# A change to a kernel

A Trainium2 kernel in raw Bass. Each change is traced through the code before it is run; then its result is given, and at the end why.

## The inputs

From the reference program:

~~~python
D_MODEL = 1024
BATCH = 1
SEQ = 256
DEPTH = 2
D_FF = 2816
CONV_K = 4
SSM_EXPAND = 2
SSM_INNER = SSM_EXPAND * D_MODEL
SSM_HEAD_DIM = 64
SSM_HEADS = SSM_INNER // SSM_HEAD_DIM
SSM_GROUPS = 4
SSM_STATE = 128
SSM_CONV_DIM = SSM_INNER + 2 * SSM_GROUPS * SSM_STATE
SSM_CHUNK = 128
DN_HEADS = 8
DN_HEAD_K = 128
DN_HEAD_V = 128
DN_K_DIM = DN_HEADS * DN_HEAD_K
DN_V_DIM = DN_HEADS * DN_HEAD_V
DN_CONV_DIM = 2 * DN_K_DIM + DN_V_DIM
DN_CHUNK = 64
IN_SPLIT_SIZES = (SSM_INNER, SSM_CONV_DIM, SSM_HEADS,
                  DN_CONV_DIM, DN_V_DIM, DN_HEADS, DN_HEADS,
                  D_MODEL, D_MODEL)
IN_DIM = sum(IN_SPLIT_SIZES)
EPS = 1e-6
CHUNK = 64
RET_HEADS = 4
RET_QK_DIM = 256
RET_V_DIM = 512
RET_QK_W = RET_HEADS * RET_QK_DIM
RET_V_W = RET_HEADS * RET_V_DIM
ROPE_THETA = 10000.0
CONV_CH = D_MODEL
CONV_WIDTH = 31
MEM_LEN = 256
X_HEADS = 4
X_HEAD_DIM = D_MODEL // X_HEADS
FFN_DIM = 2816
FFN_CONV_WIDTH = 3
IN_W = sum(IN_SPLITS)
RMS_EPS = 1e-6
def setup_inputs(seed=0):
    out = dict(first_inputs(seed))
    for name, value in second_inputs(seed + 1).items():
        if name != "x":
            out[name + "_2"] = value
    return out
def setup_inputs(seed=0):
    import zlib
    import numpy as np
    out = dict(_drawn_inputs(seed))
    spreads = {}
    factors = {'ssm_norm': 2.739,
     'dn_norm': 4.633,
     'ffn2_norm': 3.786,
     'b_gate_2': 8.0,
     'ret_gn_g_2': 6.023,
     'conv_ln_g_2': 5.057,
     'conv_ln_b_2': 5.543,
     'b_conv_out_2': 3.311,
     'norm_xattn_g_2': 8.0,
     'norm_mem_g_2': 8.0,
     'norm_ffn_g_2': 2.771,
     'ffn_dw_b_2': 4.072,
     'norm_final_g_2': 2.834}
    for name, (base, spread) in spreads.items():
        noise = np.random.default_rng([zlib.crc32(name.encode()), seed]).standard_normal(out[name].shape)
        drawn = base * np.exp(spread * noise) if base else spread * noise
        out[name] = __import__('jax').numpy.asarray(drawn.astype(out[name].dtype))
    for name, factor in factors.items():
        out[name] = (out[name] * factor).astype(out[name].dtype)
    return out
~~~

## The kernel

This version passes the check below. Parts that the changes do not touch are left out, as marked.

~~~python
from contextlib import ExitStack
from itertools import islice
import numpy as np
import concourse.bass as bass
from concourse import mybir
F32 = mybir.dt.float32
I32 = mybir.dt.int32
BF16 = mybir.dt.bfloat16
ACT = mybir.ActivationFunctionType
ALU = mybir.AluOpType
AX = mybir.AxisListType
P = 128
# ... lines 13 to 16 left out
DEPTH = 2
# ... lines 18 to 23 left out
BANK = 512
# ... lines 25 to 79 left out
def many(L, name, n, reader, first=0):
# ... lines 81 to 86 left out
class Sems:
    def __init__(self, ctx, nc):
        self.nc, self.all = nc, []
        def sem(name):
            self.all.append(ctx.enter_context(nc.semaphore(name)))
            return self.all[-1]
        self.w_loaded = [sem(f"w_loaded{i}") for i in range(RING)]
        self.w_used = sem("w_used")
# ... lines 95 to 112 left out
        self.rstd_ready = sem("rstd_ready")
# ... lines 114 to 130 left out
        self.dt_ready = sem("dt_ready")
        self.split_ready = sem("split_ready")
        self.scales_ready = sem("scales_ready")
        self.decay_ready = sem("decay_ready")
        self.mix_ready = sem("mix_ready")
        self.y_gated = sem("y_gated")
        self.squares_ready = sem("squares_ready")
        self.rnorm_ready = sem("rnorm_ready")
        self.normed = sem("normed")
        self.o_squared = sem("o_squared")
        self.beta_scaled = sem("beta_scaled")
        self.eg_ready = sem("eg_ready")
        self.masked_ready = sem("masked_ready")
        self.merge_ready = sem("merge_ready")
        self.o_gated = sem("o_gated")
        self.diag_ready = sem("diag_ready")
        self.diag_turned = sem("diag_turned")
        self.tanh_ready = sem("tanh_ready")
        self.gates_ready = sem("gates_ready")
        self.v_ready = sem("v_ready")
        self.zd_gated = sem("zd_gated")
        self.beta_stored = sem("beta_stored")
        self.beta_loaded = sem("beta_loaded")
        self.blocks_stored = sem("blocks_stored")
        self.blocks_loaded = sem("blocks_loaded")
        self.base_solved = sem("base_solved")
        self.base_stored = sem("base_stored")
        self.base_loaded = sem("base_loaded")
        self.diag_loaded = sem("diag_loaded")
        self.rotated = sem("rotated")
        self.c_normed = sem("c_normed")
        self.max_ready = sem("max_ready")
        self.probs_ready = sem("probs_ready")
        self.gate_ready = sem("gate_ready")
        self.taps_done = sem("taps_done")
        self.v_centred = sem("v_centred")
        self.squares_summed = sem("squares_summed")
        self.mem_squared = sem("mem_squared")
        self.mem_rstd = sem("mem_rstd")
        self.mem_ready = sem("mem_ready")
        self.angles_ready = sem("angles_ready")
# ... lines 172 to 177 stand in the diff
        self.hid_ready = sem("hid_ready")
        self.part_copied = sem("part_copied")
        self.h_added = sem("h_added")
    def clear(self):
        first, n = self.all[0].num, len(self.all)
        assert [s.num for s in self.all] == list(range(first, first + n))
        self.nc.gpsimd.sem_clear(range(first, first + n))
        self.nc.all_engine_barrier()
BY_SEVEN = (2, 5, 6, 9, 10)
Z_SEVEN = (1, 2, 3, 5, 6, 7)
PER1 = {"z_gated": len(Z_SEVEN), "opened": 2 + len(BY_SEVEN), "silu_ready": 2 * KF, "conv_done": 24, "features_ready": 12, "qkv_tanh": 12, "qkv_ready": 12, "z_tanh": 8, "gates_ready": 7, "base_solved": 1, "zd_gated": 4,
        "y_summed": 4, "small_by_dve": 4, "small_by_act": 5, "dt_ready": 1, "split_ready": 1,
        "scales_ready": 4, "decay_ready": 20, "mix_ready": 16, "y_gated": 16, "squares_ready": 12, "rnorm_ready": 6, "o_squared": 4, "beta_scaled": 1,
        "normed": 8, "eg_ready": 4, "masked_ready": 4, "merge_ready": 4, "o_gated": 4, "diag_ready": 1, "diag_turned": 1}
PER2 = {"silu_ready": KF, "conv_done": 1, "features_ready": 8, "small_by_dve": 1, "squares_ready": 5, "rnorm_ready": 5,
        "normed": 4, "merge_ready": 4, "tanh_ready": 8, "gates_ready": 8, "v_ready": 8, "rotated": 8, "c_normed": 8, "max_ready": 4, "probs_ready": 8,
        "gate_ready": KF, "taps_done": KF, "mem_ready": 8, "v_centred": 8, "squares_summed": 6}
def upto(L, name, n):
    return sum((PER1 if i < DEPTH else PER2).get(name, 0) for i in range(L)) + n
class Seen(dict):
    def up(self, name):
        self[name] = self.get(name, 0) + 1
        return self[name]
    def check(self, L):
        for name, n in self.items():
            if name in PER1 or name in PER2:
                assert n == upto(L + 1, name, 0), (L, name, n, upto(L + 1, name, 0))
class Lane:
    def __init__(self, e, sems, banks):
        self.e, self.sems, self.banks, self.seen = e, sems, banks, Seen()
class Tensor:
    def __init__(self, e, sems, banks, ring, xT, ones, sums, raw):
        self.e, self.sems, self.banks, self.ring, self.xT, self.ones, self.sums = e, sems, banks, ring, xT, ones, sums
        self.raw = raw
        self.whole = self.held = None
        self.used, self.next_bulk, self.next_chain = 0, 0, 0
        self.fresh = False
    def open_bulk(self, *key):
        j = BULK.at[key]
        assert j == self.next_bulk, (key, BULK.order[self.next_bulk])
        self.next_bulk += 1
# ... lines 219 to 253 left out
    def mm(self, out, lhsT, rhs, start, stop):
        ins = self.e.matmul(out, lhsT, rhs, start=start, stop=stop)
        if self.fresh:
            ins.then_inc(self.sems.w_used, 1)
# ... lines 258 to 283 left out
    def seven(self, sums, f, at, X, Y, acts, first, last, ready=None, new=False, by_token=False):
        e, sems = self.e, self.sems
# ... lines 286 to 297 left out
        def summed(n):
            e.wait_ge(sems.sum_by_pool if f in BY_POOL else sems.sum_by_dve, 4 * SUMMED[f] + n)
# ... lines 300 to 323 left out
    def opening(self, outs, done, n, again=False):
        e, sems = self.e, self.sems
# ... lines 326 to 330 left out
        for at, (m, k) in enumerate(order):
# ... lines 332 to 341 left out
    def by_seven(self, L, name, n, sums, norm=None, by_token=False, opens=True):
        e, sems = self.e, self.sems
# ... lines 344 to 350 left out
        for i in range(n) if isinstance(n, int) else n:
            X, Y = self.open_bulk(L, name, (i, 0)), self.open_bulk(L, name, (i, 1))
            if opens and norm is not None and i < OPENING[norm]:
# ... lines 354 to 357 left out
            new = norm is not None and i == (OPENING[norm] if opens else 0)
            self.seven(sums, FAST_FROM[L, name] + i, range(GROUPS), X, Y, lambda what, g: where[what](g), True, True,
                       ready if new else None, new, by_token)
    def feed_out(self, L, name, feed_name, hid):
        e, sems, th = self.e, self.sems, self.sums.th
        r = feed(L, feed_name)
        group = 0
        for j in range(PAIRS):
            X, Y = self.open_bulk(L, name, (j, 0)), self.open_bulk(L, name, (j, 1))
            k = 0
            while k < HALF:
# ... lines 369 to 380 left out
                self.seven(self.sums, FAST_FROM[L, name] + chunk, range(at, at + count), X, Y, lambda what, g: where[what](g),
# ... lines 382 to 385 left out
        e, sems = self.e, self.sems
# ... lines 387 to 395 left out
    def plain_and_seven(self, L, name, acts, sums, ready):
        e, sems = self.e, self.sems
# ... lines 398 to 411 left out
        for i in range(1, PAIRS):
            X, Y = self.open_bulk(L, name, (i, 0)), self.open_bulk(L, name, (i, 1))
            self.seven(sums, FAST_FROM[L, name] + i, range(GROUPS), X, Y, lambda what, g: where[what](g), True, True,
# ... lines 415 to 419 left out
def stream(e, sems, parts, ring, before):
    c = 0
    for dram, n in parts:
        for i in range(n):
            before(c)
            if c >= RING:
                e.wait_ge(sems.w_used, c - RING + 1)
# ... lines 427 to 433 left out
def bulk_jobs():
    spec = []
    for L in range(DEPTH):
# ... lines 437 to 445 left out
    for L in range(DEPTH, 2 * DEPTH):
        spec += both(L, "c_in", 8) + both(L, "q", 4) + both(L, "k", 4) + both(L, "v", 8)
# ... lines 448 to 454 left out
def chain_jobs():
    ss = lambda n: [(("ss", n), "act")]
    spec = ss(0)
    for L in range(DEPTH):
# ... lines 459 to 482 left out
        if L == DEPTH - 1:
# ... lines 484 to 486 left out
    for L in range(DEPTH, 2 * DEPTH):
# ... lines 488 to 492 left out
        spec += many(L, "var", 4, "act") + [((L, "c_mean", 0), "dve"), ((L, "c_var", 0), "act")]
        spec += ss(3 * L + 2)
        spec += many(L, "xs", 4, "act") + many(L, "pt", 3, "act") + many(L, "xo", 2, "act")
        spec += many(L, "pt", 1, "act", 3) + many(L, "xo", 2, "act", 2)
        spec += ss(3 * L + 3) + ss(3 * L + 4)
    return spec
BULK = Jobs(bulk_jobs(), (0, 1, 2, 3))
CHAIN = Jobs(chain_jobs(), (4, 5, 6, 7))
CHUNKS1 = 33 + 12 + 12 + 8 + 4 + 4 + 4 + 8 + 4 + 4 + 33
CHUNKS2 = 8 + 4 + 4 + 8 + 8 + 8 + 4 + 4 + 8 + 4 + 4 + 4 + 4 + 33
FEEDS = ["ffn1", "ffn2"] * DEPTH + ["up"] * DEPTH
FAST, FAST_FROM, TOKENS_FROM, PARTS_FROM = [], {}, {}, {}
def loads(c):
    return c // RING + (c % RING > 0)
def multiply_fast(L, name, at, chunks, parts, tokens, state=[0, 0], opening=0):
    FAST_FROM[L, name] = len(FAST) - opening
    FAST.extend(range(at + opening, at + chunks) if isinstance(chunks, int) else [at + i for i in chunks])
    PARTS_FROM[L, name], state[0] = state[0] - opening, state[0] + parts - opening
    if tokens:
        TOKENS_FROM[L, name], state[1] = state[1], state[1] + 4
for _L in range(DEPTH):
    multiply_fast(_L, "ffn1", _L * CHUNKS1, KF, KF, True, opening=1 + (_L == 0))
    multiply_fast(_L, "down1", _L * CHUNKS1 + KF, KF // 2, PAIRS, False)
    multiply_fast(_L, "xbc_7", _L * CHUNKS1 + 33, BY_SEVEN, len(BY_SEVEN), True)
    multiply_fast(_L, "z_7", _L * CHUNKS1 + 45, Z_SEVEN, len(Z_SEVEN), False)
    multiply_fast(_L, "z_d", _L * CHUNKS1 + 65, 4, 4, False)
    multiply_fast(_L, "gate_s", _L * CHUNKS1 + 69, 3, 3, False)
    multiply_fast(_L, "branch_d", (_L + 1) * CHUNKS1 - 33 - 2 * PAIRS, PAIRS, PAIRS, True, opening=1)
    multiply_fast(_L, "w_out", (_L + 1) * CHUNKS1 - 33 - PAIRS, PAIRS, PAIRS, True, opening=1)
    multiply_fast(_L, "ffn2", (_L + 1) * CHUNKS1 - 33, KF, KF, True, opening=1)
    multiply_fast(_L, "down2", (_L + 1) * CHUNKS1 - KF // 2, KF // 2, PAIRS, False)
for _L in range(DEPTH, 2 * DEPTH):
    _at = DEPTH * CHUNKS1 + (_L - DEPTH) * CHUNKS2
    multiply_fast(_L, "c_in", _at, 8, 8, True, opening=1 + (_L == DEPTH))
    multiply_fast(_L, "q", _at + 8, 4, 4, False)
    multiply_fast(_L, "k", _at + 12, 4, 4, False)
    multiply_fast(_L, "v", _at + 16, 8, 8, False)
    multiply_fast(_L, "g", _at + 24, 8, 8, False)
    multiply_fast(_L, "gates", _at + 32, 8, 8, False)
    multiply_fast(_L, "conv_out", _at + CHUNKS2 - 33 - 4 * PAIRS, PAIRS, PAIRS, True, opening=1)
    multiply_fast(_L, "mix_out", _at + CHUNKS2 - 33 - 3 * PAIRS, PAIRS, PAIRS, True, opening=1)
    multiply_fast(_L, "qx", _at + CHUNKS2 - 33 - 2 * PAIRS, X_HEADS, X_HEADS, True, opening=1)
# ... lines 535 to 540 stand in the diff
    return 2 * L + (name == "ffn2") if L < DEPTH else DEPTH + L
class Seven:
    def __init__(self, arena, s, tx, c, th=None):
        tiles = lambda at, n: arena[:, at:at + n * P].rearrange("p (t n) -> p t n", n=P)
        self.s = arena[:, s:s + 2 * 4 * GROUPS * P].rearrange("p (s i n) -> p s i n", s=2, i=4)
        self.tx = [tiles(tx + i * GROUPS * P, GROUPS) for i in range(4)]
        n = 2 * S + P if th is None else 3 * S + P
        c = arena[:, c:c + 2 * n].rearrange("p (s n) -> p s n", s=2)
        self.c, self.part = c[:, :, 0:2 * S].rearrange("p s (i n) -> p s i n", i=2), c[:, :, 2 * S:2 * S + P]
        if th is not None:
            self.high = c[:, :, 2 * S + P:]
            self.th = [tiles(th + i * HALF * P, HALF) for i in range(4)]
FAST_AT = 16384
TX_AT = FAST_AT + 2 * 4 * GROUPS * P
TH_AT = TX_AT + 4 * GROUPS * P
C_AT = TH_AT + 4 * HALF * P
assert C_AT + 2 * (3 * S + P) <= 30448
class First:
    def __init__(self, arena, small):
        self.at = 0
        self.arena = arena
        take = self.take
        self.qkv = take(24 * S).rearrange("p (t n) -> p t n", n=S)
        self.xbc = take(24 * S).rearrange("p (t n) -> p t n", n=S)
        self.z_s = take(16 * S).rearrange("p (t n) -> p t n", n=S)
        self.z_d = take(8 * S).rearrange("p (t n) -> p t n", n=S)
        self.gate_s = take(8 * S).rearrange("p (t n) -> p t n", n=S)
        self.gate_d = take(8 * S).rearrange("p (t n) -> p t n", n=S)
        top = self.at
        self.hid = arena[:, 0:KF * S].rearrange("p (t n) -> p t n", n=S)
        self.silu = arena[:, KF * S:(KF + 3) * S].rearrange("p (t n) -> p t n", n=S)
        self.pad = take(2 * 2 * 260).rearrange("p (s t n) -> p s t n", s=2, t=2)
        tmp = take(12 * NT * NSM)
        self.tmp = tmp.rearrange("p (i t n) -> p i t n", t=NT, n=NSM)
        self.split = tmp[:, 8 * NT * NSM:8 * NT * NSM + NT * 3 * SPREAD].rearrange("p (t i n) -> p t i n", t=NT, i=3)
        sums_at = self.at
        self.xdt = take(NT * 2048).rearrange("p (t n) -> p t n", t=NT)
        self.cbm = take(4 * 384).rearrange("p (g n) -> p g n", g=4)
        self.seg = take(3 * 768).rearrange("p (s h n) -> p s h n", s=3, h=2)
        self.seven_x = Seven(arena, sums_at, sums_at + 4096, sums_at + 6144)
        assert sums_at + 6144 + 2 * (2 * S + P) <= self.at
        self.seven_xbc = Seven(arena, 40 * S + 24 * S, 40 * S + 40 * S, sums_at + 4096)
# ... lines 583 to 585 left out
        self.seven_x.tx = self.seven_xbc.tx
        self.sq_s = take(4 * S).rearrange("p (t n) -> p t n", n=S)
        self.rn_s = take(4 * S).rearrange("p (t n) -> p t n", n=S)
        pairs = lambda: take(2 * BANK).rearrange("p (s t n) -> p s t n", s=2, t=2)
# ... lines 590 to 622 left out
        self.mtmp = arena[:, top:top + 2 * BANK].rearrange("p (s t n) -> p s t n", s=2, t=2)
# ... lines 624 to 651 left out
def norm_by_act(a, m, n, gain=None):
    e, sems, seen, bk = a.e, a.sems, a.seen, a.banks
# ... lines 654 to 679 left out
    e.activation(m.rstd, m.rstd, ACT.Exp, scale=-0.5).then_inc(sems.rstd_ready, 1)
    e.wait_ge(sems.rstd_ready, seen.up("rstd_ready"))
def norm_by_dve(v, m, n, gain):
    e, sems = v.e, v.sems
    e.wait_ge(sems.rstd_ready, n + 1)
    for k in range(KD):
        e.scalar_tensor_tensor(m.xT[:, k, :], m.hT[:, k, :], gain[:, k:k + 1], m.rstd, ALU.mult, ALU.mult).then_inc(sems.x_ready, 1)
def closing_by_dve(v, m, n, gain):
    e, sems = v.e, v.sems
    e.wait_ge(sems.rstd_ready, n + 1)
# ... lines 690 to 693 left out
for _L in range(DEPTH):
    VERSION |= {3 * _L + 1: (_L, "down1"), 3 * _L + 2: (_L, "w_out"), 3 * _L + 3: (_L, "down2")}
for _L in range(DEPTH, 2 * DEPTH):
    VERSION |= {3 * _L + 2: (_L, "mix_out"), 3 * _L + 3: (_L, "xo_out"), 3 * _L + 4: (_L, "down")}
LATE = {n: 2 if n in VERSION else 1 for n in range(CLOSE2 + 1)}
SUM_AT = {n: 9 if LATE[n] == 2 else 4 for n in range(CLOSE2)}
OPENING = {n: 1 + (n in (0, CLOSE1 + 1)) for n in range(CLOSE2)}
LATE[CLOSE1 + 1], SUM_AT[CLOSE1 + 1] = LATE[CLOSE1], SUM_AT[CLOSE1]
ADDED = {n: i + 1 for i, n in enumerate(sorted(VERSION))}
ADDS, _n = {}, 0
for _v in sorted(VERSION):
    _n -= 0 if VERSION[_v][1] in DOWN else 2
    ADDS[_v] = _n
    _n += KD
def residual_by_dve(v, m, seven, L, name, n, scale, ring):
    e, sems, seen, bk = v.e, v.sems, v.seen, v.banks
    total = m.xT[:, 0, :]
    for j in range(PAIRS):
        if j:
            if j + 1 < PAIRS:
                weights_by_dve(v, seven, ring, FAST_FROM[L, name] + j + 1)
# ... lines 715 to 727 left out
                if k > 1:
                    e.wait_ge(sems.dve_step, seen["dve_step"])
                ins = e.tensor_tensor(total, total, m.xT[:, k, :], ALU.add)
                if k < KD - 3:
                    ins.then_inc(sems.dve_step, 1)
                    seen.up("dve_step")
                else:
                    ins.then_inc(sems.squares_added, 1)
def part_by_act(a, seven, L, name, i, before=None):
    e, sems = a.e, a.sems
    e.wait_ge(sems.bulk_done, BULK.filled(L, name, (i, 0)))
    if i >= 2:
        e.wait_ge(sems.bulk_read_dve, BULK.read(L, name, (i - 2, 1)))
    elif before:
        e.wait_ge(sems.bulk_read_dve, BULK.read(L, *before))
    e.activation(seven.part[:, i % 2], a.banks[BULK.bank(L, name, (i, 0))][:, 0:P], ACT.Copy).then_inc(sems.part_copied, 1)
def opened_by_dve(v, m, L, name, low, high, i=0, rstd=None):
    e, sems, bk = v.e, v.sems, v.banks
    for dst, key in zip((low, high), ((i, 0), (i, 1))):
        e.wait_ge(sems.bulk_done, BULK.filled(L, name, key))
        e.tensor_tensor(dst, bk[BULK.bank(L, name, key)][:, 0:S], m.rstd if rstd is None else rstd, ALU.mult).then_inc(sems.bulk_read_dve, 1)
def pair_opened_by_dve(v, m, L, name, i, dst):
    e, sems, bk = v.e, v.sems, v.banks
    e.wait_ge(sems.bulk_done, BULK.filled(L, name, i))
    e.tensor_tensor(dst, bk[BULK.bank(L, name, i)].rearrange("p (t n) -> p t n", n=S),
                    m.rstd.unsqueeze(1).to_broadcast([P, 2, S]), ALU.mult).then_inc(sems.bulk_read_dve, 1)
def ffn_by_act(a, L, job, m):
    e, sems, seen = a.e, a.sems, a.seen
    r = feed(L, job)
    n = 3 * L + 2 * (job == "ffn2")
    for i in range(KF):
        if i >= OPENING[n]:
            part_by_act(a, m.seven, L, job, i)
        e.wait_ge(sems.bulk_read_dve, BULK.read(L, job, (i, 1)))
        if i >= 3:
            e.wait_ge(sems.hid_ready, KF * r + i - 2)
        e.activation(m.silu[:, i % 3, :], m.seven.c[:, i % 2, 0, :], ACT.Silu).then_inc(sems.silu_ready, 1)
        seen.up("silu_ready")
def weights_by_dve(v, seven, ring, f):
    e, sems, c = v.e, v.sems, FAST[f]
    w = ring[:, c % RING, :].rearrange("p (i n) -> p i n", i=4)
    s = seven.s[:, f % 2]
# ... lines 770 to 778 stand in the diff
def weights_by_pool(g, seven, ring, f):
    e, sems, c = g.e, g.sems, FAST[f]
    w = ring[:, c % RING, :].rearrange("p (i n) -> p i n", i=4)
    s = seven.s[:, f % 2]
    e.wait_ge(sems.w_loaded[c % RING], 16 * loads(c))
    if f >= 2:
        e.wait_ge(sems.w_used, FAST[f - 2] + 1)
    e.tensor_tensor(s[:, 0, :], w[:, 2, :], w[:, 3, :], ALU.add).then_inc(sems.sum_by_pool, 1)
    e.tensor_tensor(s[:, 2, :], w[:, 0, :], w[:, 2, :], ALU.subtract).then_inc(sems.sum_by_pool, 1)
    e.wait_ge(sems.sum_by_pool, 4 * SUMMED[f] + 1)
# ... lines 789 to 794 stand in the diff
def sums_by_dve(v, x, seven, at):
    e, sems = v.e, v.sems
    low, high, tx = x[:, 0:GROUPS, :], x[:, GROUPS:KD, :], seven.tx
    e.tensor_tensor(tx[0], low[:, :, P:S], low[:, :, 0:P], ALU.subtract).then_inc(sems.tx_by_dve, 1)
    e.wait_ge(sems.tx_by_dve, at + 1)
    e.tensor_tensor(tx[1], high[:, :, P:S], tx[0], ALU.subtract).then_inc(sems.tx_by_dve, 1)
    e.wait_ge(sems.tx_by_dve, at + 2)
    e.tensor_tensor(tx[2], high[:, :, P:S], low[:, :, P:S], ALU.subtract).then_inc(sems.tx_by_dve, 1)
    e.tensor_tensor(tx[3], high[:, :, 0:P], tx[1], ALU.subtract).then_inc(sems.tx_by_dve, 1)
def join(v, seven, L, name, i, high=None, in_place=False, to=None):
    e, sems, seen, bk = v.e, v.sems, v.seen, v.banks
    X, Y = (bk[BULK.bank(L, name, (i, b))].rearrange("p (i n) -> p i n", n=P) for b in range(2))
    c, a = seven.c[:, i % 2] if to is None else to, seven.part[:, i % 2]
    quarter = c.rearrange("p i (t n) -> p i t n", n=P)
    u, w = quarter[:, 1, 0, :], quarter[:, 1, 1, :]
    twice = lambda x: x.unsqueeze(1).to_broadcast([P, 2, P])
    e.wait_ge(sems.part_copied, PARTS_FROM[L, name] + i + 1)
    e.tensor_tensor(quarter[:, 0:2, 0, :], twice(a), X[:, 1:3, :], ALU.add).then_inc(sems.dve_step, 1)
    e.wait_ge(sems.dve_step, seen.up("dve_step"))
    e.tensor_tensor(w, u, X[:, 3, :], ALU.add).then_inc(sems.bulk_read_dve, 1)
    e.wait_ge(sems.bulk_done, BULK.filled(L, name, (i, 1)))
    e.tensor_tensor(quarter[:, 0, 1, :], u, Y[:, 1, :], ALU.add).then_inc(sems.dve_step, 1)
    e.wait_ge(sems.bulk_read_dve, BULK.read(L, name, (i, 0)))
    if in_place:
        high = c[:, 1, :]
        e.wait_ge(sems.dve_step, seen["dve_step"] + 1)
    last = (seven.high[:, i % 2] if high is None else high).rearrange("p (t n) -> p t n", n=P)
    e.tensor_tensor(last, twice(w), Y[:, 0:2, :], ALU.add).then_inc(sems.dve_step, 1)
    seen.up("dve_step")
    e.wait_ge(sems.dve_step, seen["dve_step"])
    e.tensor_tensor(quarter[:, 0, 1, :], quarter[:, 0, 1, :], Y[:, 2, :], ALU.add).then_inc(sems.bulk_read_dve, 1)
    seen.up("dve_step")
def ffn_by_dve(v, L, job, m, ring, opened=False):
    e, sems = v.e, v.sems
    r = feed(L, job)
    def hidden(i):
        e.wait_ge(sems.silu_ready, upto(L, "silu_ready", KF * (job == "ffn2") + i + 1))
        e.tensor_tensor(m.hid[:, i, :], m.silu[:, i % 3, :], m.seven.high[:, i % 2], ALU.mult).then_inc(sems.hid_ready, 1)
    n = OPENING[3 * L + 2 * (job == "ffn2")]
    for i in range(n):
        if i or not opened:
            opened_by_dve(v, m, L, job, m.seven.c[:, i, 0, :], m.seven.high[:, i], i)
        if i:
            hidden(i - 1)
    for i in range(n, KF):
        weights_by_dve(v, m.seven, ring, FAST_FROM[L, job] + i + 1)
# ... lines 841 to 843 left out
def down_by_dve(v, m, L, name, n, scale, ring, ahead=0):
    e, sems, seen = v.e, v.sems, v.seen
    total = m.xT[:, 0, :]
    for chunk in range(KF // 2):
        if ahead < chunk + 1 < KF // 2:
            weights_by_dve(v, m.seven, ring, FAST_FROM[L, name] + chunk + 1)
# ... lines 850 to 867 left out
def feed_by_pool(g, m, L, job):
    e, sems = g.e, g.sems
    r = feed(L, job)
    def hidden(k):
        low, high, th = m.hid[:, k, :], m.hid[:, HALF + k, :], [t[:, k, :] for t in m.seven.th]
        e.wait_ge(sems.hid_ready, KF * r + HALF + k + 1)
        e.tensor_tensor(th[0], low[:, P:S], low[:, 0:P], ALU.subtract).then_inc(sems.pool_step, 1)
        e.wait_ge(sems.pool_step, g.seen.up("pool_step"))
        e.tensor_tensor(th[2], high[:, P:S], low[:, P:S], ALU.subtract)
        e.tensor_tensor(th[1], high[:, P:S], th[0], ALU.subtract).then_inc(sems.pool_step, 1)
        e.wait_ge(sems.pool_step, g.seen.up("pool_step"))
        e.tensor_tensor(th[3], high[:, 0:P], th[1], ALU.subtract).then_inc(sems.th_ready, 1)
    for k in range(HALF):
        hidden(k)
def first_act(a, m, m2, L, par):
    e, sems, seen, bk = a.e, a.sems, a.seen, a.banks
# ... lines 884 to 1019 left out
    seven = m.seven_x
    for name, dst, before in (("z_d", m.z_d, None), ("gate_s", m.gate_s, "z_d")):
# ... lines 1022 to 1144 left out
    if L == DEPTH - 1:
        e.wait_ge(sems.mem_loaded, 16)
        for j in range(KD):
            e.activation(m2.memx[:, j, :], m2.mem[:, j, :], ACT.Square).then_inc(sems.mem_squared, 1)
    ffn_by_act(a, L, "ffn2", m)
    if L == DEPTH - 1:
        rotary_by_act(a, m2)
        e.preload_act_table_set(LN_EXP)
        e.wait_ge(sems.chain_done, CHAIN.filled("ss_mem", 0))
        e.activation(m2.rstd_m, bk[CHAIN.bank("ss_mem", 0)][:, 0:S], ACT.Ln, scale=1.0 / D, bias=EPS).then_inc(sems.chain_read_act, 1)
        e.wait_ge(sems.chain_read_act, CHAIN.read("ss_mem", 0))
        e.activation(m2.rstd_m, m2.rstd_m, ACT.Exp, scale=-0.5).then_inc(sems.mem_rstd, 1)
    seen.check(L)
def first_dve(v, m, m2, L, par, par_next, cst, ring, ones):
    e, sems, seen, bk = v.e, v.sems, v.seen, v.banks
# ... lines 1160 to 1168 left out
    if L:
        weights_by_dve(v, m.seven, ring, FAST_FROM[L, "ffn1"] + OPENING[3 * L])
    norm_by_dve(v, m, 3 * L, cols("ffn1_norm", 8))
    if L == 0:
        opened_by_dve(v, m, L, "ffn1", m.seven.c[:, 0, 0, :], m.seven.high[:, 0], 0)
        weights_by_dve(v, m.seven, ring, FAST_FROM[L, "ffn1"] + OPENING[3 * L])
# ... lines 1175 to 1199 left out
    ts(t(6), t(2), 1.0, None, ALU.subtract).then_inc(sems.dve_step, 1)
    e.wait_ge(sems.dve_step, seen.up("dve_step"))
    tt(t(6), t(1), t(6), ALU.subtract).then_inc(sems.dve_step, 1)
# ... lines 1203 to 1210 left out
    tt(t(4), t(0), m.sp, ALU.subtract).then_inc(sems.small_by_dve, 1)
# ... lines 1212 to 1247 left out
    def running_sums():
# ... lines 1249 to 1261 left out
        for at, of, n in ((0, 0, SSM_HEADS), (SSM_HEADS, ACOL, DN_HEADS)):
            tt(parts[2][:, :, at:at + n], m.acs[:, :, of:of + n], parts[0][:, :, at:at + n], ALU.subtract).then_inc(sems.dve_step, 1)
# ... lines 1264 to 1269 left out
        tt(parts[2], parts[2], parts[1], ALU.subtract).then_inc(sems.split_ready, 1)
# ... lines 1271 to 1307 left out
    weights_by_dve(v, m.seven_z, ring, FAST_FROM[L, "z_7"])
# ... lines 1309 to 1328 left out
    for p in range(STEPS):
        name, i = BESIDE[p]
        if p == STEPS - 1:
            weights_by_dve(v, m.seven_x, ring, FAST_FROM[L, "z_d"])
        if name == "z_s":
            if i + 1 in Z_SEVEN:
                weights_by_dve(v, m.seven_z, ring, FAST_FROM[L, "z_7"] + Z_SEVEN.index(i + 1))
# ... lines 1336 to 1368 left out
    f = FAST_FROM[L, "z_d"]
# ... lines 1370 to 1410 left out
    for i in range(4):
# ... lines 1412 to 1414 left out
        for hh in range(2):
            for t_ in range(NT):
                hd = 2 * i + hh
                ins = (ts(m.dec[:, hd, t_, :], b[:, (hh * NT + t_) * P:(hh * NT + t_ + 1) * P],
                          m.acs[:, t_, ACOL + hd:ACOL + hd + 1], 0.0, ALU.subtract, ALU.min))
# ... lines 1420 to 1441 left out
    for j in range(BASE - 1):
# ... lines 1443 to 1447 left out
        tt(x[:, below, 0:cols_], x[:, below, 0:cols_], some, ALU.subtract).then_inc(sems.dve_step, 1)
# ... lines 1449 to 1492 left out
    weights_by_dve(v, m.seven_d, ring, FAST_FROM[L, "branch_d"] + 1)
    for i in range(PAIRS):
        if i:
            if i + 1 < PAIRS:
                weights_by_dve(v, m.seven_d, ring, FAST_FROM[L, "branch_d"] + i + 1)
# ... lines 1498 to 1515 left out
    weights_by_dve(v, m.seven, ring, FAST_FROM[L, "w_out"] + 1)
    residual_by_dve(v, m, m.seven, L, "w_out", 3 * L + 2, 0.5, ring)
    weights_by_dve(v, m.seven, ring, FAST_FROM[L, "ffn2"] + 1)
# ... lines 1519 to 1521 left out
    if L == DEPTH - 1:
        rotary_by_dve(v, m2, cst)
# ... lines 1524 to 1526 left out
    if L == DEPTH - 1:
        e.wait_ge(sems.rstd_ready, CLOSE1 + 1)
        e.tensor_copy(m2.rstd_both, m.rstd).then_inc(sems.dve_step, 1)
# ... lines 1530 to 1532 left out
def first_pool(g, m, L, cst, ring):
    e, sems, seen = g.e, g.sems, g.seen
    feed_by_pool(g, m, L, "ffn1")
    for i in range(len(BY_SEVEN)):
        weights_by_pool(g, m.seven_xbc, ring, FAST_FROM[L, "xbc_7"] + i)
# ... lines 1538 to 1545 left out
def first_pe(t, m, m2, L, par, cst):
    e, sems = t.e, t.sems
# ... lines 1548 to 1592 left out
            e.matmul(bank[:, 2 * NSM:2 * NSM + 8], const("after"), la[:, 0, ACOL:NSM], start=True, stop=True).then_inc(sems.chain_done, 1)
# ... lines 1594 to 1772 left out
    if L == DEPTH - 1:
        bank = t.open_chain("ss_mem", 0)
        e.wait_ge(sems.mem_squared, KD)
        for j in range(KD):
            ins = e.matmul(bank[:, 0:S], const("ones"), m2.memx[:, j, :], start=(j == 0), stop=(j == KD - 1))
# ... lines 1778 to 1781 left out
class Second:
    def __init__(self, arena, small):
# ... lines 1784 to 1798 left out
        self.rot = take(2 * BANK).rearrange("p (s t n) -> p s t n", s=2, t=2)
# ... lines 1800 to 1819 left out
        self.seven_x = Seven(arena, 20720, 30448, 27632)
# ... lines 1821 to 1830 left out
def second_act(a, m, L, par):
    e, sems, seen, bk = a.e, a.sems, a.seen, a.banks
    col = lambda name, i=0: par[:, C2[name] + i:C2[name] + i + 1]
    pair = lambda b: b.rearrange("p (t n) -> p t n", n=S)
    norm_by_act(a, m, 3 * L + 1, None if L == DEPTH else par[:, C2["mix_norm"]:C2["mix_norm"] + KD])
    e.preload_act_table_set(SILU_TANH)
    seven = m.seven_x
    for i in range(8):
        if i >= OPENING[3 * L + 1]:
            part_by_act(a, seven, L, "c_in", i)
        e.wait_ge(sems.bulk_read_dve, BULK.read(L, "c_in", (i, 1)))
        e.activation(m.th[:, i % 2, :], m.th[:, i % 2, :], ACT.Tanh, scale=0.5).then_inc(sems.tanh_ready, 1)
        seen.up("tanh_ready")
    for i in range(4):
        part_by_act(a, seven, L, "q", i, ("c_in", (6 + i, 1)))
# ... lines 1846 to 1890 left out
    def memory_rows(n):
        for t in range(NT):
            e.wait_ge(sems.bulk_done, BULK.filled(L, "vx", (n, t)))
            b = bk[BULK.bank(L, "vx", (n, t))]
            e.activation(m.vx[:, t, n * BANK:(n + 1) * BANK], b[:, :], ACT.Copy).then_inc(sems.bulk_read_act, 1)
# ... lines 1896 to 1960 left out
def second_dve(v, m, L, par, cst, ring):
    e, sems, seen, bk = v.e, v.sems, v.seen, v.banks
# ... lines 1963 to 1968 left out
    weights_by_dve(v, m.seven_x, ring, FAST_FROM[L, "c_in"] + OPENING[3 * L + 1])
# ... lines 1970 to 1973 left out
    if L == DEPTH:
        e.wait_ge(sems.rstd_ready, 3 * L + 2)
        tt(m.rstd_both, m.rstd_both, m.rstd, ALU.mult).then_inc(sems.dve_step, 1)
        e.wait_ge(sems.dve_step, seen.up("dve_step"))
        opened_by_dve(v, m, L, "c_in", m.seven_x.c[:, 0, 0, :], m.th[:, 0, :], 0, m.rstd_both)
    norm_by_dve(v, m, 3 * L + 1, cols("mix_norm", 8))
    tokens_by_dve(v, m, m.seven_x, 3 * L + 1, TOKENS_FROM[L, "c_in"])
    if L == DEPTH:
# ... lines 1982 to 2008 left out
    f = FAST_FROM[L, "c_in"]
    n = OPENING[3 * L + 1]
    for i in range(n):
        if i or L > DEPTH:
            opened_by_dve(v, m, L, "c_in", m.seven_x.c[:, i, 0, :], m.th[:, i, :], i, m.rstd_both if L == DEPTH else None)
        if i:
            gated_c(i - 1)
    for i in range(n, 8):
        weights_by_dve(v, m.seven_x, ring, f + i + 1)
        e.wait_ge(sems.dve_step, seen["dve_step"])
        join(v, m.seven_x, L, "c_in", i, m.th[:, i % 2, :])
# ... lines 2020 to 2023 left out
    for n in range(8):
# ... lines 2025 to 2028 left out
        join(v, m.seven_x, L, name, i, in_place=True)
# ... lines 2030 to 2038 left out
        tt(dst[:, 2 * i, :], m.rot[:, 0, 0, :], m.rot[:, 1, 1, :], ALU.subtract).then_inc(sems.dve_step, 1)
# ... lines 2040 to 2042 left out
    def centred(hd):
# ... lines 2044 to 2049 left out
        for t in range(NT):
            x = m.v[:, t, hd * BANK:(hd + 1) * BANK]
            ts(x, x, mean[:, t:t + 1], None, ALU.subtract).then_inc(sems.v_centred, 1)
            seen.up("v_centred")
    f = FAST_FROM[L, "v"]
# ... lines 2055 to 2106 left out
    weights_by_dve(v, m.seven_x, ring, FAST_FROM[L, "conv_out"] + 1)
# ... lines 2108 to 2110 left out
    for i in range(PAIRS):
        if i:
            if i + 1 < PAIRS:
                weights_by_dve(v, m.seven_x, ring, FAST_FROM[L, "conv_out"] + i + 1)
# ... lines 2115 to 2136 left out
    weights_by_dve(v, m.seven_x, ring, FAST_FROM[L, "mix_out"] + 1)
    residual_by_dve(v, m, m.seven_x, L, "mix_out", 3 * L + 2, 0.5, ring)
    weights_by_dve(v, m.seven, ring, FAST_FROM[L, "qx"] + 1)
# ... lines 2140 to 2158 left out
    for i in range(1, X_HEADS):
        if i + 1 < X_HEADS:
            weights_by_dve(v, m.seven, ring, FAST_FROM[L, "qx"] + i + 1)
        join(v, m.seven, L, "qx", i, in_place=True, to=m.qx[:, 2 * i:2 * i + 2, :])
        maximum(i - 1)
        if i > 1:
            scaled_probs(i - 2)
    maximum(X_HEADS - 1)
    scaled_probs(X_HEADS - 2)
    scaled_probs(X_HEADS - 1)
    weights_by_dve(v, m.seven, ring, FAST_FROM[L, "xo_out"] + 1)
    e.wait_ge(sems.chain_read_act, CHAIN.read(L, "xo", X_HEADS - 1))
    sums_by_dve(v, m.ox, m.seven, TOKENS_FROM[L, "xo_out"])
    residual_by_dve(v, m, m.seven, L, "xo_out", 3 * L + 3, 1.0, ring)
    weights_by_dve(v, m.seven, ring, FAST_FROM[L, "up"] + 1)
    norm_by_dve(v, m, 3 * L + 3, cols("ffn_norm", 8))
    tokens_by_dve(v, m, m.seven, 3 * L + 3, TOKENS_FROM[L, "up"])
    e.memset(m.gp[:, :, 0:GPAD], 0.0).then_inc(sems.dve_step, 1)
    seen.up("dve_step")
    def taps(i):
        e.wait_ge(sems.gate_ready, upto(L, "gate_ready", i + 1))
        y = m.gy[:, i % 3, :]
        stt(y, m.gp[:, i % 2, 0:S], col("fw", FFN_CONV_W * i), y, ALU.mult, ALU.add).then_inc(sems.dve_step, 1)
        e.wait_ge(sems.dve_step, seen.up("dve_step"))
        stt(y, m.gp[:, i % 2, 1:1 + S], col("fw", FFN_CONV_W * i + 1), y, ALU.mult, ALU.add).then_inc(sems.taps_done, 1)
        seen.up("taps_done")
    def gated(i):
        e.wait_ge(sems.silu_ready, upto(L, "silu_ready", i + 1))
        tt(m.hid[:, i, :], m.gy[:, i % 3, :], m.seven.c[:, i % 2, 0, :], ALU.mult).then_inc(sems.hid_ready, 1)
    for i in range(KF):
        if i:
            weights_by_dve(v, m.seven, ring, FAST_FROM[L, "up"] + i + 1)
            join(v, m.seven, L, "up", i, m.gp[:, i % 2, GPAD:])
        else:
            opened_by_dve(v, m, L, "up", m.seven.c[:, 0, 0, :], m.gp[:, 0, GPAD:])
        taps(i)
        if i:
            gated(i - 1)
    weights_by_dve(v, m.seven, ring, FAST_FROM[L, "down"] + 1)
    gated(KF - 1)
    down_by_dve(v, m, L, "down", 3 * L + 4, 1.0, ring, ahead=1)
    if L == 2 * DEPTH - 1:
        e.wait_ge(sems.rstd_ready, CLOSE2 + 1)
        e.wait_ge(sems.raw_ready, scaled(CLOSE2) + KD)
# ... lines 2203 to 2209 stand in the diff
        e.wait_ge(sems.pool_step, seen.up("pool_step"))
# ... lines 2211 to 2216 stand in the diff
        halve(x, 2)
        last(x)
    e.wait_ge(sems.conv_done, upto(L, "conv_done", 1))
    e.tensor_tensor(m.sq_c[:, 0:4, :], m.c[:, 0:4, :], m.c[:, 4:8, :], ALU.add).then_inc(sems.pool_step, 1)
    e.wait_ge(sems.pool_step, seen.up("pool_step"))
    halve(m.sq_c, 2)
    last(m.sq_c)
    e.wait_ge(sems.squares_ready, upto(L, "squares_ready", RET_HEADS + 1))
    e.tensor_tensor(m.sq_c[:, 0:4, :], m.sq_c[:, 0:4, :], m.sq_c[:, 4:8, :], ALU.add).then_inc(sems.squares_summed, 1)
    seen.up("squares_summed")
    seen.check(L)
def second_pe(t, m, L, cst):
    e, sems = t.e, t.sems
    ident, ones = cst[:, K0["ident"]:K0["ident"] + P], cst[:, K0["ones"]:K0["ones"] + P]
    xT = m.xT
    def by_token(name, acts, n, between=None):
        out = [t.open_bulk(L, name, (n, tt)) for tt in range(NT)]
        for half in range(2):
            if half and between:
                between()
            w = t.chunk().rearrange("p (k n) -> p k n", k=4)
            for kk in range(4):
                k = 4 * half + kk
                for tt in range(NT):
                    ins = t.mm(out[tt][:, :], acts[:, k, tt * P:(tt + 1) * P], w[:, kk, :], k == 0, k == KD - 1)
                    if k == KD - 1:
                        ins.then_inc(sems.bulk_done, 1)
    t.by_seven(L, "c_in", 8, m.seven_x, 3 * L + 1)
    t.by_seven(L, "q", 4, m.seven_x)
    t.by_seven(L, "k", 4, m.seven_x)
    t.by_seven(L, "v", 8, m.seven_x, by_token=True)
    t.by_seven(L, "g", 8, m.seven_x)
    t.by_seven(L, "gates", 8, m.seven_x)
    def scores(hd):
        bank = t.open_chain(L, "scores", hd)
        e.wait_ge(sems.rotated, upto(L, "rotated", RET_HEADS + hd + 1))
        for j in range(2):
            e.matmul(bank[:, 0:S], m.k[:, 2 * hd + j, 0:P], m.q[:, 2 * hd + j, :], start=(j == 0), stop=(j == 1))
        for j in range(2):
            ins = e.matmul(bank[:, S:384], m.k[:, 2 * hd + j, P:S], m.q[:, 2 * hd + j, P:S], start=(j == 0), stop=(j == 1))
        ins.then_inc(sems.chain_done, 1)
    def sums(name, i, src):
# ... lines 2259 to 2340 left out
    if L == 2 * DEPTH - 1:
        t.square_sums(CLOSE2)
def rotary_by_act(a, m):
    e, sems = a.e, a.sems
# ... lines 2345 to 2348 left out
def rotary_by_dve(v, m, cst):
    e, sems, seen = v.e, v.sems, v.seen
# ... lines 2351 to 2364 left out
    ts(turns, turns, whole, None, ALU.subtract).then_inc(sems.dve_step, 1)
# ... lines 2366 to 2380 left out
def program(nc, hT_d, memT_d, pos_d, p1, w1, p2, w2, cst_d, dmask_d, outT):
    with ExitStack() as ctx:
# ... lines 2383 to 2392 left out
        banks = [ctx.enter_context(nc.psum_tensor(f"bank{i}", [P, BANK], F32)) for i in range(8)]
        sems = Sems(ctx, nc)
# ... lines 2395 to 2397 left out
        m2 = Second(arena, small)
        sums = Seven(arena, FAST_AT, TX_AT, C_AT, TH_AT)
        def raw(n):
            at = 48 * S if n in (3 * DEPTH + 3, 3 * DEPTH + 6) else 56 * S
            return arena[:, at:at + KD * S].rearrange("p (k n) -> p k n", n=S)
        for m in (m1, m2):
            m.hT, m.xT, m.rstd, m.seven, m.raw = hT, xT, rstd, sums, raw
        sems.clear()
        with nc.Block() as block:
            @block.sync
            def _(e):
# ... lines 2409 to 2413 left out
                def before(c):
# ... lines 2415 to 2421 left out
                    if c == CHUNKS1 + CHUNKS1 // 2:
                        e.wait_ge(sems.bulk_read_dve, BULK.read(0, "down2", (PAIRS - 1, 1)))
                        e.dma_start(pars[0][:, 0:N2], p2[0]).then_inc(sems.par_loaded[0], 16)
                    if c == 2 * CHUNKS1 - 30:
                        e.wait_ge(sems.bulk_read_dve, BULK.read(1, "w_out", (PAIRS - 1, 1)))
                        e.dma_start(m2.pos, pos_d).then_inc(sems.pos_loaded, 16)
                        e.dma_start(m2.mem, by_tile(memT_d)).then_inc(sems.mem_loaded, 16)
                        e.dma_start(m2.dmask.rearrange("p h n -> p (h n)"), dmask_d).then_inc(sems.dmask_loaded, 16)
                    if c == 2 * CHUNKS1 + CHUNKS2 // 2:
                        e.wait_ge(sems.bulk_read_dve, BULK.read(1, "down2", (PAIRS - 1, 1)))
                        e.dma_start(pars[1][:, 0:N2], p2[1]).then_inc(sems.par_loaded[1], 16)
                stream(e, sems, ((w1, 2 * CHUNKS1), (w2, 2 * CHUNKS2)), ring, before)
                for i in range(4):
                    e.wait_ge(sems.h_closed, KD + 2 * i + 2)
                    e.dma_start(by_tile(outT)[:, 2 * i:2 * i + 2, :], hT[:, 2 * i:2 * i + 2, :]).then_inc(sems.out_stored, 16)
                e.wait_ge(sems.out_stored, 64)
            @block.scalar
            def _(e):
                e.dma_start(pars[0][:, 0:KD], p1[0][:, 0:KD]).then_inc(sems.gain_loaded, 16)
                for i in range(4):
                    two = slice(2 * i, 2 * i + 2)
                    e.dma_start(hT[:, two, :], hT_d.rearrange("(k p) n -> p k n", p=P)[:, two, :]).then_inc(sems.h_loaded[i], 16)
                a = Lane(e, sems, banks)
                for L in range(DEPTH):
                    first_act(a, m1, m2, L, pars[L % 2])
                e.wait_ge(sems.gain_made, 1)
                norm_by_act(a, m1, CLOSE1, m1.both_gains)
                for L in range(DEPTH, 2 * DEPTH):
                    e.wait_ge(sems.par_loaded[L % 2], 32)
                    second_act(a, m2, L, pars[L % 2])
                norm_by_act(a, m2, CLOSE2, cst[:, K0["fin2"]:K0["fin2"] + KD])
            @block.vector
            def _(e):
                v = Lane(e, sems, banks)
                for L in range(DEPTH):
                    first_dve(v, m1, m2, L, pars[L % 2], pars[(L + 1) % 2], cst, ring, ones)
                for L in range(DEPTH, 2 * DEPTH):
                    second_dve(v, m2, L, pars[L % 2], cst, ring)
            @block.gpsimd
            def _(e):
                g = Lane(e, sems, banks)
# ... lines 2463 to 2469 stand in the diff
                t = Tensor(e, sems, banks, ring, xT, ones, sums, raw)
                for L in range(DEPTH):
                    first_pe(t, m1, m2, L, pars[L % 2], cst)
                for L in range(DEPTH, 2 * DEPTH):
                    second_pe(t, m2, L, cst)
                assert t.used == 2 * (CHUNKS1 + CHUNKS2) * TILES, t.used
                assert t.next_bulk == len(BULK.order) and t.next_chain == len(CHAIN.order)
def by_columns(w):
    n = w.shape[1]
    return w.reshape(KD, P, n // 256, 2, P).transpose(2, 1, 3, 0, 4).reshape(-1, P, SLOT)
def by_pairs(w):
    n = w.shape[1] // 2
    return w.reshape(KD, P, 2, n // P, P).transpose(3, 1, 2, 0, 4).reshape(-1, P, SLOT)
def by_features(w):
    k = w.shape[0] // P
    tiles = w.reshape(k, P, KD, P).transpose(2, 0, 1, 3).reshape(-1, TILES, P, P)
    return tiles.transpose(0, 2, 1, 3).reshape(-1, P, SLOT)
def by_sevens(w):
    t = w.reshape(2, HALF, P, PAIRS, 2, P).transpose(3, 1, 4, 0, 2, 5).reshape(-1, GROUPS, 4, P, P)
    return t.transpose(0, 3, 2, 1, 4).reshape(-1, P, SLOT)
def per_feature(v):
    if v.ndim == 1:
        return v.reshape(-1, P).T
    return v.reshape(v.shape[0], -1, P).transpose(2, 1, 0).reshape(P, -1)
def on_all(v):
    return np.broadcast_to(v.reshape(1, -1), (P, v.size))
def constants(fin1, fin2):
    i = np.arange(P)
    out = np.zeros((P, NK), np.float32)
    def put(name, v):
        out[:, K0[name]:K0[name] + v.shape[1]] = v
    upto = (i[:, None] <= i[None, :]).astype(np.float32)
    put("ident", np.eye(P, dtype=np.float32))
    put("ones", np.ones((P, P), np.float32))
    put("upto", upto)
    put("after", (i[:, None] > i[None, :]).astype(np.float32))
    put("causal", np.concatenate([upto, np.ones((P, P), np.float32), upto], 1))
    eye = np.eye(BASE, dtype=np.float32)
    put("eye", np.concatenate([np.tile(eye[:, odd::2].reshape(1, -1), (HALF_P, 1)) for odd in range(2)]))
    put("pick", ((i[:, None] % SPREAD == i[None, :SPREAD]) & (i[:, None] < 3 * SPREAD)).astype(np.float32))
    put("inv_freq", (np.float32(1) / np.float32(10000) ** (np.arange(0, 256, 2, dtype=np.float32) / np.float32(256)))[:, None])
    put("fin1", per_feature(fin1))
# ... lines 2512 to 2539 left out
def by_token_columns(w):
    return w.reshape(2, 4, P, -1, BANK).transpose(3, 0, 2, 1, 4).reshape(-1, P, SLOT)
def pack_second(a, l):
    w = a["w_in_2"][l]
    q, k, v, g, c_in, gates = (w[:, i:j] for i, j in ((0, 1024), (1024, 2048), (2048, 4096), (4096, 6144), (6144, 8192),
# ... lines 2545 to 2547 left out
    chunks = [by_pairs(c_in), by_columns(q), by_columns(k), by_columns(v), by_columns(g), by_columns(gates),
# ... lines 2549 to 2554 left out
def kernel(**inputs):
# ... lines 2556 to 2558 left out
    first = [pack_first(a, l) for l in range(DEPTH)]
    second = [pack_second(a, l) for l in range(DEPTH)]
    arrays = {
        "hT_d": a["x"][0].T, "memT_d": a["mem_2"][0].T, "pos_d": on_all(a["positions_2"].astype(np.int32)),
        "p1": np.stack([p for _, p in first]), "w1": np.concatenate([w for w, _ in first]),
        "p2": np.stack([p for _, p in second]), "w2": np.concatenate([w for w, _ in second]),
# ... lines 2565 to 2573 left out
~~~

## The check

Each version is built for the chip and then run in the instruction-level simulator with its race detector on. The run must end, and the outputs must be finite and agree with the reference within bounds. A version can fail by a data race, a semaphore race, a deadlock, NaN or inf, wrong values, a read of memory that it has not written, or a refusal by the build. The simulator fills memory that was never written with NaN and refuses most reads of bytes that still belong to an earlier tile.

## Change 1, to the kernel above

~~~diff
--- before.py
+++ after.py
@@ -172,6 +172,8 @@
         self.rotary_ready = sem("rotary_ready")
         self.sum_by_dve = sem("sum_by_dve")
         self.sum_by_pool = sem("sum_by_pool")
+        self.first_copied = sem("first_copied")
+        self.first_summed = [sem(f"first_summed{i}") for i in range(2)]
         self.tx_by_dve = sem("tx_by_dve")
         self.th_ready = sem("th_ready")
         self.pool_step = sem("pool_step")
@@ -535,6 +537,8 @@
     multiply_fast(_L, "xo_out", _at + CHUNKS2 - 33 - PAIRS, PAIRS, PAIRS, True, opening=1)
     multiply_fast(_L, "up", _at + CHUNKS2 - 33, KF, KF, True, opening=1)
     multiply_fast(_L, "down", _at + CHUNKS2 - KF // 2, KF // 2, PAIRS, False)
+BY_DMA = {FAST_FROM[_L, "c_in"] + _i: 0 for _L in range(DEPTH, 2 * DEPTH) for _i in range(1 + (_L == DEPTH), 40)}
+BY_DMA = {_f: _n for _n, _f in enumerate(BY_DMA)}
 BY_POOL = {FAST_FROM[_L, "xbc_7"] + _i for _L in range(DEPTH) for _i in range(len(BY_SEVEN))}
 SUMMED = [sum((_g in BY_POOL) == (_f in BY_POOL) for _g in range(_f)) for _f in range(len(FAST))]
 def feed(L, name):
@@ -770,9 +774,13 @@
     e.wait_ge(sems.w_loaded[c % RING], 16 * loads(c))
     if f >= 2:
         e.wait_ge(sems.w_used, FAST[f - 2] + 1)
-    e.tensor_tensor(s[:, 0, :], w[:, 2, :], w[:, 3, :], ALU.add).then_inc(sems.sum_by_dve, 1)
-    e.tensor_tensor(s[:, 2, :], w[:, 0, :], w[:, 2, :], ALU.subtract).then_inc(sems.sum_by_dve, 1)
-    e.wait_ge(sems.sum_by_dve, 4 * SUMMED[f] + 1)
+    if f in BY_DMA:
+        e.tensor_tensor(s[:, 2, :], w[:, 0, :], w[:, 2, :], ALU.subtract).then_inc(sems.sum_by_dve, 2)
+        e.wait_ge(sems.first_summed[f % 2], 16 * first_sums(f))
+    else:
+        e.tensor_tensor(s[:, 0, :], w[:, 2, :], w[:, 3, :], ALU.add).then_inc(sems.sum_by_dve, 1)
+        e.tensor_tensor(s[:, 2, :], w[:, 0, :], w[:, 2, :], ALU.subtract).then_inc(sems.sum_by_dve, 1)
+        e.wait_ge(sems.sum_by_dve, 4 * SUMMED[f] + 1)
     e.tensor_tensor(s[:, 1, :], s[:, 0, :], w[:, 0, :], ALU.subtract).then_inc(sems.sum_by_dve, 1)
     e.wait_ge(sems.sum_by_dve, 4 * SUMMED[f] + 3)
     e.tensor_tensor(s[:, 3, :], w[:, 1, :], s[:, 1, :], ALU.subtract).then_inc(sems.sum_by_dve, 1)
@@ -789,6 +797,15 @@
     e.tensor_tensor(s[:, 1, :], s[:, 0, :], w[:, 0, :], ALU.subtract).then_inc(sems.sum_by_pool, 1)
     e.wait_ge(sems.sum_by_pool, 4 * SUMMED[f] + 3)
     e.tensor_tensor(s[:, 3, :], w[:, 1, :], s[:, 1, :], ALU.subtract).then_inc(sems.sum_by_pool, 1)
+def first_sums(f):
+    return sum(_f <= f and (f - _f) % 2 == 0 for _f in BY_DMA)
+def first_sum_by_dma(g, seven, w, f):
+    e, sems, c = g.e, g.sems, FAST[f] - DEPTH * CHUNKS1
+    s = seven.s[:, f % 2, 0, :]
+    e.wait_ge(sems.w_used, FAST[f - 2] + 1)
+    e.dma_start(s, w[c][:, 2 * BANK:3 * BANK]).then_inc(sems.first_copied, 16)
+    e.wait_ge(sems.first_copied, 16 * (BY_DMA[f] + 1))
+    e.dma_start(s, w[c][:, 3 * BANK:4 * BANK], accum_op=ALU.add).then_inc(sems.first_summed[f % 2], 16)
 def tokens_by_dve(v, m, seven, n, at):
     v.e.wait_ge(v.sems.x_ready, scaled(n) + KD)
     sums_by_dve(v, m.xT, seven, at)
@@ -2203,7 +2220,7 @@
         for k in range(0, KD, 2):
             tt(m.hT[:, k:k + 2, :], m.raw(CLOSE2)[:, k:k + 2, :], m.rstd.unsqueeze(1).to_broadcast([P, 2, S]), ALU.mult).then_inc(sems.h_closed, 2)
     seen.check(L)
-def second_pool(g, m, L):
+def second_pool(g, m, L, w):
     e, sems, seen = g.e, g.sems, g.seen
     def halve(x, n):
         e.tensor_tensor(x[:, 0:n, :], x[:, 0:n, :], x[:, n:2 * n, :], ALU.add).then_inc(sems.pool_step, 1)
@@ -2211,6 +2228,9 @@
     def last(x):
         e.tensor_tensor(x[:, 0, :], x[:, 0, :], x[:, 1, :], ALU.add).then_inc(sems.squares_summed, 1)
         seen.up("squares_summed")
+    e.wait_ge(sems.rstd_ready, 3 * L + 2)
+    for i in range(OPENING[3 * L + 1], 40):
+        first_sum_by_dma(g, m.seven_x, w, FAST_FROM[L, "c_in"] + i)
     for hd in range(RET_HEADS):
         e.wait_ge(sems.squares_ready, upto(L, "squares_ready", hd + 1))
         x = m.sq_o[:, 4 * hd:4 * hd + 4, :]
@@ -2463,7 +2483,7 @@
                 for L in range(DEPTH):
                     first_pool(g, m1, L, cst, ring)
                 for L in range(DEPTH, 2 * DEPTH):
-                    second_pool(g, m2, L)
+                    second_pool(g, m2, L, w2)
                     feed_by_pool(g, m2, L, "up")
             @block.tensor
             def _(e):
~~~

### Trace

1. The diff, hunk by hunk.
 - Sems: three new semaphores, `first_copied` and `first_summed[0..1]`, between `sum_by_pool` and `tx_by_dve`.
 - Module level: `BY_DMA` maps fast index f to a running number, for f from `FAST_FROM[L,"c_in"]` plus 2 (L=2) or 1 (L=3) up to +39.
 - `weights_by_dve`: for such f the write of `s[:,0,:]` is dropped, the `s[:,2,:]` write increments by 2, and a wait on `first_summed[f % 2]` precedes the `s[:,1,:]` write.
 - New `first_sums` and `first_sum_by_dma`: a copy of quarter 2 of `w[c]` to s0, then an accumulating DMA of quarter 3.
 - `second_pool` takes `w`, waits on `rstd_ready`, and issues all these pairs before its old work.
 - The caller passes `w2`.

2. Are the indices right? For L=2, `multiply_fast` sets `FAST_FROM = len(FAST) - 2` and extends from `at + 2`, so F+2 is c_in chunk 2. The counts 8+4+4+8+8+8 give 40, so F+39 is the last gates chunk. For L=3 the range starts at F+1. That is 38+39 = 77 entries, numbered 0 to 76, the same order as the Pool loops. `conv_out` starts its DVE sums at `FAST_FROM + 1` = F+40, outside the map. The counts agree.

3. Is the DRAM source right? `c = FAST[f] - DEPTH * CHUNKS1` is 2 for the first entry, and w2 begins with `by_pairs(c_in)`. For L=3 the first is CHUNKS2 + 1. A chunk is [P, 2048] and the ring view splits it in four runs of 512, so `w[c][:, 2 * BANK:3 * BANK]` is `w[:, 2, :]` and the next run is `w[:, 3, :]`. s0 = quarter 2 + quarter 3, as before. The destination is one [128, 512] slice with partitions in dim 0. The Trainium skill (DMA: Bandwidth & Descriptors) allows accumulation only on DMAs issued from GpSimd, which is where this one stands. The dtypes of w2 and ring are in left-out lines, but a cast is permitted from the same engine.

4. Are the copy and the accumulate ordered? That page warns that an accumulating DMA loses other writes in flight and that two DMAs on one queue are not ordered. Between them stands `wait_ge(sems.first_copied, 16 * (BY_DMA[f] + 1))`. Entry 0 waits for 16, entry 38 for 624, entry 76 for 1232. The next copy is issued only after that wait, so one copy is in flight at a time and each full count belongs to it.

5. Can two accumulates fill one `first_summed` count? Entries f and f+2 share a semaphore. The copy for f+2 waits for `w_used >= FAST[f] + 1`. PE cannot finish chunk f before the DVE gives it s1 and s3, and the DVE waits for the full `16 * first_sums(f)` before those. For L=2, F+2 gives 16, F+3 gives 16 on the other semaphore, F+4 gives 32. Across layers, L=2's last entries have long been consumed. Two sums may be in flight together only with different parity, hence on different semaphores and slots.

6. Is the DMA write of s0 ordered after old readers of slot f % 2? Readers are PE and the DVE's own `s[:,1,:]` read for f-2. The `w_used` wait covers PE, and PE's use of s1 follows the DVE read, so that is covered too. The first entries have `FAST[f-2]` in a previous phase, on another arena area, so `w_used` alone says little. There `seven_x.s` is 20720 to 24816, while the shared `sums` has tx at 20480 and th at 22528 to 28160: overlap. `wait_ge(rstd_ready, 3 * L + 2)` (8, then 11) requires the norm after the finished residual, whose final products need every down matmul, hence all reads of th. tx is older still. Pool itself wrote th earlier. The cover holds as far as the printed lines go.

7. Does PE see a complete s0? In the old order the counts are 1 = s0, 2 = s2, 3 = s1, 4 = s3. Now s2 raises the count by 2 at once, while s0 may still be in flight, so a PE read of s0 after only `summed(1)` or `summed(2)` would race. The body of `seven` is left out (lines 300 to 323), but `join` tells which product is where. `part` is X[0] and it is added to X[1:3], so X holds w0, w1, s1, s2. `last` and the final add take Y[0:2] and Y[2], so Y holds w3, s0, s3. `join` waits for X's completion before `(i,1)`, and bulk jobs are counted in order X, Y. If X is issued first, PE has already waited for s1, count 3, before it reaches s0 in Y. Count 3 comes only after the DVE's wait on `first_summed`, so s0 has landed. An order in which PE reads s0 before it has waited for count 3 would break this; the printed structure speaks for X finished first.

8. The DVE counts: s2 makes 4S+2, s1 makes 4S+3, s3 waits for 4S+3 and makes 4S+4. `SUMMED` still counts 4 per f, and an increment of 2 is already used on `h_closed`. The removed wait for +1 ordered s0 before s1; the new wait on `first_summed` replaces it.

9. Does the move on Pool hang? Its old work starts with `squares_ready` for head 0. In `second_pe` the six `by_seven` calls from c_in to gates precede `scores`, and the head squares appear to come from the outputs after scores, so Pool had nothing to do before gates finished. The DMAs need `w_used`, which PE advances with the DVE's sums; for the DMAs of f these are the sums up to f-2, which need only Pool's earlier DMAs. No cycle arises there.

10. Does the early DVE call hang? `weights_by_dve(..., "c_in" + OPENING)` stands before `norm_by_dve`, and now blocks until Pool passes `rstd_ready >= 3L+2`. For L=3, value 11 comes from ACT and PE after `down_by_dve` ended, earlier on the DVE. For L=2, value 8 comes from `norm_by_act(7)`, after CLOSE1. If that needed a DVE step in left-out lines 1970 to 1973, it would hang. The `rstd_both` copy, the visible DVE step that must precede it, is at the end of `first_dve`. The place of the `closing_by_dve` call is not printed. This remains an open risk, not a shown cycle.

11. Remaining places: semaphores stay consecutive for `clear`, since all come from `sem`. Every BY_DMA f reaches `weights_by_dve`, as the c_in loop shows with `f + i + 1`; the calls for q to gates lie partly in left-out lines. Sharing a port between DVE and descriptor generation costs time only.

12. Weighed: no fault follows from printed lines. The riskiest new access is PE's read of s0 beside the DMA that fills it, closed by the DVE's `wait_ge(sems.first_summed[f % 2], ...)` ahead of count 3, given X before Y. Second is the early DVE block at L=2, which would be a deadlock. The forecast is that the version passes.

Verdict before the run: it passes the check (chance of passing: 74 in 100).

### Result

The version passed the check. It also gave the right result on a Trainium2 chip.

## Why change 1 passed

A near version failed with a semaphore race:

~~~text
SemaphoreRace: DVE (I-9210) waits for semaphore $191 first_summed >= 32, which can be met by Pool (I-14551) (incremented it to 16), Pool (I-14553) (incremented it to 32) and also by Pool (I-14551) (incremented it to 16), Pool (I-14555) (incremented it to 48): on hardware the wait may pass after either.
~~~

From that version to this one:

~~~diff
--- before.py
+++ after.py
@@ -173,5 +173,6 @@
         self.sum_by_dve = sem("sum_by_dve")
         self.sum_by_pool = sem("sum_by_pool")
-        self.first_summed = sem("first_summed")
+        self.first_copied = sem("first_copied")
+        self.first_summed = [sem(f"first_summed{i}") for i in range(2)]
         self.tx_by_dve = sem("tx_by_dve")
         self.th_ready = sem("th_ready")
@@ -538,5 +539,5 @@
     multiply_fast(_L, "down", _at + CHUNKS2 - KF // 2, KF // 2, PAIRS, False)
 BY_DMA = {FAST_FROM[_L, "c_in"] + _i: 0 for _L in range(DEPTH, 2 * DEPTH) for _i in range(1 + (_L == DEPTH), 40)}
-BY_DMA = {_f: 32 * (_n + 1) for _n, _f in enumerate(BY_DMA)}
+BY_DMA = {_f: _n for _n, _f in enumerate(BY_DMA)}
 BY_POOL = {FAST_FROM[_L, "xbc_7"] + _i for _L in range(DEPTH) for _i in range(len(BY_SEVEN))}
 SUMMED = [sum((_g in BY_POOL) == (_f in BY_POOL) for _g in range(_f)) for _f in range(len(FAST))]
@@ -776,5 +777,5 @@
     if f in BY_DMA:
         e.tensor_tensor(s[:, 2, :], w[:, 0, :], w[:, 2, :], ALU.subtract).then_inc(sems.sum_by_dve, 2)
-        e.wait_ge(sems.first_summed, BY_DMA[f])
+        e.wait_ge(sems.first_summed[f % 2], 16 * first_sums(f))
     else:
         e.tensor_tensor(s[:, 0, :], w[:, 2, :], w[:, 3, :], ALU.add).then_inc(sems.sum_by_dve, 1)
@@ -797,11 +798,13 @@
     e.wait_ge(sems.sum_by_pool, 4 * SUMMED[f] + 3)
     e.tensor_tensor(s[:, 3, :], w[:, 1, :], s[:, 1, :], ALU.subtract).then_inc(sems.sum_by_pool, 1)
+def first_sums(f):
+    return sum(_f <= f and (f - _f) % 2 == 0 for _f in BY_DMA)
 def first_sum_by_dma(g, seven, w, f):
     e, sems, c = g.e, g.sems, FAST[f] - DEPTH * CHUNKS1
     s = seven.s[:, f % 2, 0, :]
     e.wait_ge(sems.w_used, FAST[f - 2] + 1)
-    e.dma_start(s, w[c][:, 2 * BANK:3 * BANK]).then_inc(sems.first_summed, 16)
-    e.wait_ge(sems.first_summed, BY_DMA[f] - 16)
-    e.dma_start(s, w[c][:, 3 * BANK:4 * BANK], accum_op=ALU.add).then_inc(sems.first_summed, 16)
+    e.dma_start(s, w[c][:, 2 * BANK:3 * BANK]).then_inc(sems.first_copied, 16)
+    e.wait_ge(sems.first_copied, 16 * (BY_DMA[f] + 1))
+    e.dma_start(s, w[c][:, 3 * BANK:4 * BANK], accum_op=ALU.add).then_inc(sems.first_summed[f % 2], 16)
 def tokens_by_dve(v, m, seven, n, at):
     v.e.wait_ge(v.sems.x_ready, scaled(n) + KD)
~~~

The easiest place to break is counting the DMA completions. The Pool queue issues the copy for the next f while the accumulating DMA for f may still be in flight; `wait_ge(sems.w_used, FAST[f - 2] + 1)` does not wait for that accumulate. In this version they cannot fill one count: copies raise `first_copied`, and `wait_ge(sems.first_copied, 16 * (BY_DMA[f] + 1))` lets only one copy be in flight. Accumulates raise `first_summed[f % 2]`. The next accumulate on the same semaphore is two entries later, behind a `w_used` wait that should follow the DVE's own wait.

The near version put all of them on one `first_summed`. Its first DVE wait is for 32. The message lets I-14551 with I-14553, or I-14551 with I-14555, meet it; likely these are the first copy, its accumulate and the next copy. The DVE could then read `s[:, 0, :]` before the second quarter is added.

The rule comes from the message. The Trainium skill (DMA: Bandwidth & Descriptors) gives its ground: up to 16 engines count separately, so two DMAs in flight need separate semaphores when a wait counts only one of them and nothing orders the other after that wait or after the increments it counts. The chip run was right for this version; the near version on a chip is not run.

The trace in hindsight. The forecast was right. Steps 4 and 5 decided it: one copy in flight, and accumulates in flight together only with different parity. Recounted: 38 + 39 = 77 entries; waits of 16, 624 and 1232; `first_sums` giving 16, 16, 32; s at 20720 to 24816, th at 22528 to 28160; rstd counts 8 and 11. Step 5 leans on where `w_used` is raised, partly left out. Step 7 assigns the sums to X and Y and assumes X first, while the body of `seven` is left out. Steps 9 and 10 lean on unseen `second_pe` and `second_dve` lines. The run settles step 10's doubt about a deadlock at L=2, and showed no race on `s[:, 0, :]`.

To carry over. When a chain of DMAs replaces compute writes, list for each wait every DMA on that semaphore that may be in flight together, and check that each one the wait does not count is ordered after the wait or after the increments that the wait counts.
